# A change to a kernel

A Trainium2 kernel in Tile. Each change is traced through the code before it is run; then its result is given, and at the end why.

## The inputs

From the reference program:

~~~python
D_MODEL = 1024
BATCH = 1
SEQ = 256
DEPTH = 2
GRID_W = 64
CTX_LEN = 256
EPS = 1e-6
DEEPNORM_ALPHA = (2 * DEPTH) ** 0.25
DEEPNORM_BETA = (8 * DEPTH) ** -0.25
RET_HEADS = 8
RET_DK = 64
RET_DV = 128
RET_CHUNK = 128
RET_W = RET_HEADS * RET_DV
ATT_HEADS = 16
ATT_KV_HEADS = 4
ATT_DH = 64
ATT_W = ATT_HEADS * ATT_DH
Q_BLOCK = 128
ROPE_THETA = 10000.0
CONV_CH = 1024
CONV_K = 31
N_EXPERTS = 64
TOP_K = 8
N_GROUPS = 8
TOPK_GROUPS = 4
D_EXPERT = 256
D_SHARED = 256
ROUTED_SCALE = 2.5
MOE_BLOCK = 128
N_BRANCHES = 3
SPLIT_SIZES = (RET_HEADS * RET_DK, RET_HEADS * RET_DK, RET_W, RET_W,
               ATT_W, ATT_KV_HEADS * ATT_DH, ATT_KV_HEADS * ATT_DH,
               2 * CONV_CH, N_BRANCHES * D_MODEL)
D_IN = sum(SPLIT_SIZES)
kernel_name = 'hybrid_dit_retention_gqa_conformer_moe'
~~~

The reference program's inputs, by name, type and shape:

~~~text
x: float32 [1, 256, 1024]
c: float32 [1, 1024]
ctx: float32 [1, 256, 1024]
c_ctx: float32 [1024]
w_ada: float32 [2, 1024, 6144]
b_ada: float32 [2, 6144]
w_in: float32 [2, 1024, 9728]
ret_decay_logit: float32 [2, 2, 8]
att_q_norm: float32 [2, 64]
att_k_norm: float32 [2, 64]
conv_dw: float32 [2, 31, 1024]
conv_db: float32 [2, 1024]
conv_ln_g: float32 [2, 1024]
conv_ln_b: float32 [2, 1024]
w_ret_o: float32 [2, 1024, 1024]
w_att_o: float32 [2, 1024, 1024]
w_conv_o: float32 [2, 1024, 1024]
w_out: float32 [2, 1024, 1024]
ln1_g: float32 [2, 1024]
ln1_b: float32 [2, 1024]
w_router: float32 [2, 1024, 64]
router_bias: float32 [2, 64]
w_exp_gate: float32 [2, 64, 1024, 256]
w_exp_up: float32 [2, 64, 1024, 256]
w_exp_down: float32 [2, 64, 256, 1024]
w_sh_gate: float32 [2, 1024, 256]
w_sh_up: float32 [2, 1024, 256]
w_sh_down: float32 [2, 256, 1024]
ln2_g: float32 [2, 1024]
ln2_b: float32 [2, 1024]
~~~

## The kernel

This version passes the check below. Parts that the changes do not touch are left out, as marked.

~~~python
import numpy as np
from contextlib import ExitStack, contextmanager
import concourse.bass as bass
import concourse.tile as tile
from concourse import mybir
from concourse.bass import ds
from concourse.hw_specs import get_activation_tables
F32 = mybir.dt.float32
FR = mybir.dt.float32r
BF = mybir.dt.bfloat16
I32 = mybir.dt.int32
AF = mybir.ActivationFunctionType
OP = mybir.AluOpType
AX = mybir.AxisListType
PSUM = bass.MemoryType.PSUM
DRAM = bass.MemoryType.DRAM
D = 1024
T = 256
L = 2
EPS = 1e-6
# ... lines 21 to 28 stand in the diff
            44, 44, 40, 40, 36, 36, 36, 32, 32, 32, 28, 28, 28, 20],
        1: [144, 124, 112, 108, 104, 100, 88, 88, 84, 80, 76, 76, 64, 64, 64, 60, 60, 56, 52, 52, 52, 48, 44, 44, 40, 40, 40,
            40, 40, 40, 36, 36, 36, 36, 36, 32, 32, 32, 28, 28, 28, 28, 28, 24, 24, 24, 24, 20, 20, 20, 20, 20, 20, 16,
            16, 16, 16, 16, 16, 12, 12, 12, 12, 8]}
def spread(caps):
    kind = [(c > 64) + (c > 128) for c in caps]
    return sorted(range(NE), key=lambda s: ((kind[:s].count(kind[s]) + 0.5) / kind.count(kind[s]), s))
def blocks(cap):
    return [cap] if cap <= 128 else [128, cap - 128]
_C = {}
# ... lines 39 to 45 stand in the diff
S_RQ, S_RK, S_RV, S_RG, S_AQ, S_AK, S_AV, S_CU, S_GT = 0, 2, 4, 8, 12, 16, 17, 18, 26
def body(ctx, tc, A, out, dbg=None):
    nc = tc.nc
    pe, act, dve, pool, sp = nc.tensor, nc.scalar, nc.vector, nc.gpsimd, nc.sync
    def mkpool(name, bufs, space=None):
        kw = {} if space is None else {"space": space}
        return ctx.enter_context(tc.tile_pool(name=name, bufs=bufs, **kw))
    consts = mkpool("consts", 1)
    wk = mkpool("work", 2)
    ps = mkpool("psum", 1, PSUM)
    dr = mkpool("dram", 1, DRAM)
    def dump(name, ap):
        if dbg is not None and name in dbg:
            sp.dma_start(dbg[name], ap)
    nchunk = [0]
    def hilo(hi, lo, src, eng=dve):
        act.activation(hi, src, AF.Copy)
        eng.tensor_tensor(lo, src, hi, op=OP.subtract)
    WP, turns = [], {"raw": 0, "parts": 0}
    share = [0]
    @contextmanager
    def split_on_pool(every):
        share.append(share[0])
        share[0] = every
        yield
        share[0] = share.pop()
    @contextmanager
    def weight_pool(name, raw, parts, own=False):
        with tc.tile_pool(name=name, bufs=1, reuse_waits="tile") as p:
            WP.append(dict(pool=p, raw=raw, parts=parts, own=own))
            yield
            WP.pop()
# ... lines 78 to 86 left out
    def load(ap):
        p, n = buffer("raw")
        w = p.tile([128, 2048], F32, name="raw", tag="raw", bufs=n)
        sp.dma_start(w, ap)
        return w
    def piece(w, j, nk):
        p, n = buffer("parts")
        hi, lo = (p.tile([128, 1024], FR, name=z, tag=z, bufs=n) for z in ("whi", "wlo"))
        nchunk[0] += 1
        hilo(hi, lo, w[:, j * 1024:j * 1024 + 1024], pool if share[0] and nchunk[0] % share[0] == 0 else dve)
        return tuple(z.rearrange("p (k n) -> p k n", k=nk) for z in (hi, lo))
# ... lines 98 to 102 left out
    def w_ada(l, j):
        return A["w_ada"][l * 24 + j]
    cv = consts.tile([128, 8, 2], F32, name="cv")
    sp.dma_start(cv, A["cond"].rearrange("p (k n) -> p k n", k=8))
    FIRST = (0, 4, 1, 5, 2, 6, 3, 7)
# ... lines 108 to 110 left out
    first = [load(w_ada(0, j)) for j in FIRST[:2]]
    cst = consts.tile([128, NCONST], F32, name="cst")
    sp.dma_start(cst, A["consts"])
    bT_ada = consts.tile([128, L, 6, 8], F32, name="bT_ada")
# ... lines 115 to 117 left out
    for t in range(4):
        rows.append(wk.tile([128, D], F32, name="row", tag="row", bufs=4))
        sp.dma_start(rows[t], A["tokens"][t * 128:t * 128 + 128])
    first += [load(w_ada(0, j)) for j in FIRST[4:]]
    def C(n, p=128):
        o, w = _C[n]
        return cst[:p, o:o + w]
    ident = C("ident")
# ... lines 126 to 139 left out
    def banks(*which):
        mms.append(which)
        yield
        mms.pop()
    def bank(tag="mm", bufs=1):
        if tag == "mm":
            mm_turn[mms[-1]] = i = mm_turn.get(mms[-1], -1) + 1
            tag = f"mm{mms[-1][i % len(mms[-1])]}"
        return ps.tile([128, 512], F32, name=tag, tag=tag, bufs=bufs)
    def mm(o, a, b, start, stop):
        ops = []
        for x, y in zip(a, b):
            ops += [(x[0], y[0]), (x[0], y[1])]
            if len(x) == 2:
# ... lines 154 to 168 stand in the diff
    def rsqrt(o, var, n):
        act.activation(o, var, AF.Ln, bias=eps[:o.shape[0]], scale=n)
        act.activation(o, o, AF.Exp, scale=-0.5)
    act.activation(cv, cv, AF.Silu)
    modrow = dr.tile([L, 6, 16, 128], F32, name="modrow")
    modT = consts.tile([128, L, 6, 8, 2], F32, name="modT")
    for m in (1, 4):
        dve.tensor_scalar(bT_ada[:, :, m], bT_ada[:, :, m], 1.0, None, op0=OP.add)
# ... lines 177 to 209 stand in the diff
        return t
    def mod_b(P, l, m, who, bufs=1):
        t = P.tile([128, D], F32, name=f"mod{m}", tag=f"mod{m}", bufs=bufs)
        ap = modrow[l:l + 1, m].rearrange("o (k w) c -> o w k c", w=2)[:, who]
        sp.dma_start(t.rearrange("p (k c) -> p k c", c=128), ap.to_broadcast([128, 8, 128]))
        return t
    lg = consts.tile([128, L * 16], F32, name="lg")
# ... lines 217 to 219 left out
    act.activation(e_, t_, AF.Exp, scale=-1.0)
# ... lines 221 to 231 left out
    lgx = consts.tile([128, 3, L * 8], F32, name="lgx")
    lg4 = lg.rearrange("p (l w h) -> p l w h", l=L, w=2)
    lgo = lgx.rearrange("p i (l h) -> p i l h", l=L)
    dve.tensor_scalar(lgo[:, 0], lg4[:, :, 1], -1.0, None, op0=OP.mult)
    dve.tensor_scalar(lgo[:, 1], lg4[:, :, 0], 256.0, None, op0=OP.mult)
# ... lines 237 to 243 stand in the diff
        return wk.tile([128, 512], F32, name=name, tag="act", bufs=3)
    def pool_of(name, side=None):
        return tc.tile_pool(name=name, bufs=1, reuse_waits="tile", side=side)
    def after_norm(l, m, ln):
        f = wk.tile([128, 2, 8, 2], F32, name="fuse", tag="fuse", bufs=1)
        g, b = (lnT[:, ln + i, :, None].to_broadcast([128, 8, 2]) for i in range(2))
        dve.tensor_tensor(f[:, 0], modT[:, l, m + 1], g, op=OP.mult)
# ... lines 251 to 253 left out
    def enter(x, w, mod, hi, lo, halves=(0, 1)):
        for c in halves:
# ... lines 256 to 260 left out
            for k in range(4):
                ks = slice(k * 128, k * 128 + 128)
                f, b = (z[:, 4 * c + k, w:w + 1] for z in mod)
                act.activation(h_[:, ks], p[:, ks], AF.Identity, bias=b, scale=f)
            hilo(hi[:, 4 * c:4 * c + 4], lo[:, 4 * c:4 * c + 4], h_.rearrange("p (k n) -> p k n", k=4))
    def enter_mix(x, t, mod, halves=(0, 1)):
        ts = slice(t * 128, t * 128 + 128)
        enter(x, t // 2, mod, hb[:, 0:8, ts], hb[:, 8:16, ts], halves)
    def row(name):
# ... lines 270 to 284 stand in the diff
        NQ = 512 if l == 0 else T
        NT = NQ // 128
        NS = NQ // T
        def wi(s):
            return ready.pop((l, s), None) or slab(A["w_in"][l * 38 + s])
        def wo(i, s):
            return slab(A["w_o"][(l * 4 + i) * 4 + s])
        def projT(w, n):
            o = [bank(), bank()]
            for h in range(2):
                for c in range(2):
                    mm(o[c][:, :n], [tuple(z[:, k, c * 128:c * 128 + 128] for z in w[h]) for k in range(4)],
                       [tuple(z[:, :n] for z in hT[4 * h + k]) for k in range(4)], h == 0, h == 1)
            return o
        def proj(w, src, nt):
            o = [bank().rearrange("p (a b) -> p a b", a=2) for _ in range(nt // 2)]
            for t in range(nt):
                for h in range(2):
# ... lines 303 to 334 stand in the diff
                        for c in range(2):
                            mm(b[c][:, :NQ], [tuple(z[:, k, c * 128:c * 128 + 128] for z in w[h]) for k in range(4)],
                               [bT[4 * h + k] for k in range(4)], h == 0, h == 1)
                    for i in range(2):
                        if len(merged) < 8:
                            if i == 0:
                                mg = row("mg")
                            m = mg[:, i * NQ:i * NQ + NQ]
                            dve.tensor_tensor(m, b[i][:, :NQ], sg[i], op=OP.mult)
                            merged.append(m)
                        else:
# ... lines 346 to 351 stand in the diff
                    bT = newT()
                    for p in retention(l, P, NQ, NS, NT, lambda s, nt: proj(wi(s), hT, nt),
# ... lines 354 to 368 stand in the diff
        st = wk.tile([128, 2, 6], F32, name="bst", tag="bst")
        mv = wk.tile([128, 2], F32, name="mv", tag="mv")
        for i in range(2):
            dve.bn_stats(st[:, i], x_[:, i * 512:i * 512 + 512])
        dve.bn_aggr(mv, st)
# ... lines 374 to 384 left out
        dve.tensor_scalar(y.bitcast(I32), v.bitcast(I32), 1, None, op0=OP.logical_shift_right)
# ... lines 386 to 391 left out
    def conv(l, P, NQ, NS, proj_t, newT):
# ... lines 393 to 396 left out
        def conv_tile(t):
            pa, pg = proj_t(t)
            sg = actt("sg")[:, :NQ]
# ... lines 400 to 431 left out
        def conv_out(bT):
            for t in range(8):
                hilo(bT[t][0], bT[t][1], ys[t])
            return bT
        return conv_tile, conv_norm, conv_out
    def retention(l, P, NQ, NS, NT, proj_r, proj_t, bT):
        delta = C("delta").rearrange("p (j i) -> p j i", j=2)
# ... lines 439 to 457 left out
        for half in range(2):
# ... lines 459 to 473 left out
            for pr in range(2):
                vb = proj_r(S_RV + half * 2 + pr, 4)
                vh, vl = (wk.tile([128, 4, 256], FR, name=n, tag="row", bufs=4) for n in ("vh", "vl"))
                for i in range(2):
                    h = lambda z: z.rearrange("p a (h e) -> p a h e", h=2)
                    vs, vc = P.tile([128, 2, 2], F32, name="vs", tag="vs", bufs=2), actt("vc").rearrange("p (a b) -> p a b", a=2)
# ... lines 480 to 485 left out
                for hh in range(2):
                    rgs.append(P.tile([128, NQ], F32, name="rg", tag="rg", bufs=2))
                    act.activation(rgs[hh], gt[hh][:, :NQ], AF.Silu)
                ln_exp_set()
                for hh in range(2):
                    head = half * 4 + pr * 2 + hh
# ... lines 492 to 496 left out
                    for w in range(NS):
                        qs = slice(w * T, w * T + T)
                        pairs = [(0, ml), (1, mx)] if w == 0 else [(1, ml)]
                        for ip, (kp, mk) in enumerate(pairs):
                            s_p = bank("tr", 2)
# ... lines 502 to 509 left out
                            vs = slice(hh * 128, hh * 128 + 128)
# ... lines 511 to 513 left out
                    sq = actt("sq")[:, :NQ]
                    act.activation(sq, yp[:, :NQ], AF.Square)
                    vp = bank("aux", 2)
                    pe.matmul(vp[:, :NQ], mean_e, sq, start=True, stop=True)
                    rs = actt("rs")[:, :NQ]
                    rsqrt(rs, vp[:, :NQ], 1.0)
                    dve.tensor_tensor(y, yp[:, :NQ], rs, op=OP.mult)
# ... lines 521 to 608 stand in the diff
        NS = NT // 2
        caps = CAPS[l]
        seq = spread(caps)
        with pool_of(f"moe{l}") as K, ExitStack() as es:
            def keep(name, shape, dt=F32):
                return K.tile(shape, dt, name=name)
            eid = keep("eid", [1, 64], I32)
# ... lines 616 to 626 left out
            mT = [(hb[:, k, :NQ], hb[:, 8 + k, :NQ]) for k in range(8)]
# ... lines 628 to 637 left out
            sc, sel, m, gate = (rt(n, [128, NT, 64]) for n in ("sc", "sel", "m", "gate"))
            mb = rt("mb", [128, NT, 64], BF)
            gateT = rt("gateT", [64, NQ])
            def choose(t):
# ... lines 642 to 663 left out
                dve.tensor_scalar(gm, gm, 1.0, BIG, op0=OP.subtract, op1=OP.mult)
                dve.tensor_tensor(sel8, sel8, kept, op=OP.add)
                dve.max(et, sel[:, t])
                dve.match_replace(m[:, t], et, sel[:, t], BIG)
                dve.tensor_tensor(m[:, t], m[:, t], sel[:, t], op=OP.not_equal)
                dve.tensor_copy(mb[:, t], m[:, t])
                dve.tensor_tensor(gate[:, t], sc[:, t], m[:, t], op=OP.mult)
# ... lines 671 to 679 stand in the diff
                for i in range(2):
                    mm(o, [xh(4 * h + 2 * i + k) for k in range(2)], [tuple(z[:, k] for z in w[i]) for k in range(2)],
                       h == 0 and i == 0, h == 1 and i == 1)
            def swiglu(o, b, n):
                sg = K.tile([128, 256], F32, name="sgl", tag="sgl", bufs=2)
                act.activation(sg[:n], b[:n, 0:256], AF.Silu)
                dve.tensor_tensor(o[:n], b[:n, 256:512], sg[:n], op=OP.mult)
# ... lines 687 to 727 left out
            def put(t, c, o):
                if c == 0:
                    ysh[t] = row("ysh")
                act.activation(ysh[t][:, c * 512:c * 512 + 512], o, AF.Copy)
                if c == 1:
                    act.dma_start(yd[t * 128:t * 128 + 128], ysh[t])
            def shared(*tiles):
# ... lines 735 to 737 left out
                for t in tiles:
                    steps[0](t)
                    with split_on_pool(1):
                        steps[1](t)
            steps = []
            xr = {}
            with split_on_pool(0):
                w = [slab(A["w_o"][(l * 4 + 3) * 4 + s]) for s in range(4)]
                for t in range(NT):
                    if t % 2 == 0:
# ... lines 748 to 762 stand in the diff
                    enter(x, t // 2, mod, h2T[t][0], h2T[t][1])
                    if t == NT - 1:
                        for u in range(NT // 2):
# ... lines 766 to 769 left out
            cp = bank("aux", 2)
            for t in range(NT):
# ... lines 772 to 777 stand in the diff
            dve.tensor_scalar(key, key, kcol, None, op0=OP.is_gt)
            dve.tensor_reduce(rank, key, axis=AX.X, op=OP.add)
            perm = rt("perm", [64, 64])
            dve.tensor_scalar(perm, C("iota", 64)[:, 0:64], rank, None, op0=OP.is_equal)
            ep = bank("aux", 2)
            pe.matmul(ep[0:1, 0:64], C("eid", 64), perm, start=True, stop=True)
# ... lines 784 to 861 left out
                dve.tensor_scalar(fx[:, :m], tab[:, :m, 1], -1.0, C("dummy"), op0=OP.add, op1=OP.mult)
# ... lines 863 to 923 left out
            if not gather:
# ... lines 925 to 927 left out
                E = es.enter_context(pool_of(f"slots{l}"))
# ... lines 929 to 940 left out
            def turned(xg, rows_):
                n = 64 if rows_ <= 64 else rows_
                xt = [slot() for _ in range(2 if n == 64 else 4)]
                for c in range(2):
                    p = bank("tr", 2)
                    for k in range(4):
                        pe.transpose(p[:, k * rows_:k * rows_ + rows_],
                                     xg[:rows_, (4 * c + k) * 128:(4 * c + k) * 128 + 128], ident[:rows_, :rows_])
                    pv = p[:, :4 * rows_].rearrange("p (k n) -> p k n", k=4)
                    if n == 64:
                        hilo(xt[c][:, :, 0:rows_], xt[c][:, :, 64:64 + rows_], pv)
                    else:
                        hilo(xt[c][:, :, :n], xt[2 + c][:, :, :n], pv)
                if n == 64:
                    return lambda k: (xt[k // 4][:, k % 4],)
                return lambda k: (xt[k // 4][:, k % 4, :n], xt[2 + k // 4][:, k % 4, :n])
# ... lines 957 to 1063 left out
                    def add(t, c, o):
                        cs = slice(c * 512, c * 512 + 512)
                        dve.scalar_tensor_tensor(acc[t][:, cs], o, gcol[:, t:t + 1], acc[t][:, cs],
                                                 op0=OP.mult, op1=OP.add)
# ... lines 1068 to 1086 left out
            E = es.enter_context(pool_of(f"hidden{l}"))
# ... lines 1088 to 1126 left out
            with pool_of(f"post{l}") as P:
# ... lines 1128 to 1132 left out
                def add(t, eng):
                    eng.tensor_tensor(fs[t], fs[t], g5[t // 2], op=OP.mult)
                    dve.scalar_tensor_tensor(xs[t], xs[t], ALPHA, fs[t], op0=OP.mult, op1=OP.add)
                def leave(t, eng):
                    dve.tensor_tensor(xs[t], xs[t], gb, op=OP.mult)
                    eng.tensor_tensor(xs[t], xs[t], bb, op=OP.add)
                    act.dma_start((xd if l + 1 < L else out)[t * 128:t * 128 + 128], xs[t])
# ... lines 1140 to 1176 left out
                if l + 1 < L:
                    with tc.high_priority(offset=-100):
                        for t in range(NT):
                            leave(t, pool)
    xT = start.enter_context(pool_of("tokens")).tile([128, 8, 512], F32, name="xT")
    for t in range(4):
        for c in range(2):
            p = bank("tr", 2)
# ... lines 1185 to 1191 stand in the diff
            ws = slice(w * T, w * T + T)
            f, b = (modT[:, 0, m, k, w:w + 1] for m in (1, 0))
            act.activation(hb[:, k, ws], xT[:, k, ws], AF.Identity, bias=b, scale=f)
            dve.tensor_scalar(h_[:, ws], xT[:, k, ws], f, b, op0=OP.mult, op1=OP.add)
        dve.tensor_tensor(hb[:, 8 + k], h_, hb[:, k], op=OP.subtract)
    with pool_of("start") as P:
        z = P.tile([128, D], F32, name="z0")
# ... lines 1199 to 1201 left out
    for l in range(L):
        with weight_pool(f"w_mix{l}", l, l):
            merged = mix(l)
        moe(l, merged, A["tokens"] if l == 0 else xd)
def constants():
    c = np.zeros((128, NCONST), np.float32)
    def put(n, v):
        o, w = _C[n]
        c[:, o:o + w] = v
# ... lines 1211 to 1217 left out
    f32 = np.float32
    inv = (f32(10000.0) ** (-np.arange(16, dtype=f32) / f32(16))).astype(f32)
    t = np.arange(T)
    r_, c_ = (t // 64).astype(f32), (t % 64).astype(f32)
    ang = np.concatenate([r_[:, None] * inv, c_[:, None] * inv], 1).astype(f32)
    put("cos", np.cos(ang).reshape(2, 128, 32).transpose(1, 0, 2).reshape(128, 64))
    put("sin", np.sin(ang).reshape(2, 128, 32).transpose(1, 0, 2).reshape(128, 64))
# ... lines 1225 to 1230 stand in the diff
    g = {k: np.asarray(v) for k, v in i.items()}
    def slabs(w):
        l, d, n = w.shape
        return w.reshape(l, 8, 128, n // 256, 256).transpose(0, 3, 2, 1, 4).reshape(l * (n // 256), 128, 2048)
    a = {}
    a["consts"] = constants()
    a["tokens"] = np.concatenate([g["x"][0], g["ctx"][0]], 0)
# ... lines 1238 to 1244 left out
    ao = g["w_att_o"].reshape(L, 2, 2, 4, 64, D).transpose(0, 1, 3, 2, 4, 5).reshape(L, D, D)
# ... lines 1246 to 1263 left out
def kernel(**inputs):
# ... lines 1265 to 1268 left out
    A = {k: nc.dram_tensor(f"in_{k}", v.shape, mybir.dt.from_np(v.dtype), kind="ExternalInput").ap() for k, v in a.items()}
# ... lines 1270 to 1274 left out
~~~

## The check

Each version is built for the chip and then run in the instruction-level simulator with its race detector on. The run must end, and the outputs must be finite and agree with the reference within bounds. A version can fail by a data race, a semaphore race, a deadlock, NaN or inf, wrong values, a read of memory that it has not written, or a refusal by the build. The simulator fills memory that was never written with NaN and refuses most reads of bytes that still belong to an earlier tile. Tile gives a tile its slot at its first write; tiles of one tag take their slots in the order in which the code first writes them, while other ready work may be reordered; a deadlock over slots is found when the kernel is built.

## Change 1, to the kernel above

~~~diff
--- before.py
+++ after.py
@@ -21,8 +21,10 @@
 ALPHA = (2 * L) ** 0.25
 NE = 64
 BIG = 3.0e38
-CONV_BACK, QUERY_BACK = 300, 350
-SHARE = {"ret": (1, 1), "att": (2, 2)}
+CONV_BACK = 300
+HEAD = 2
+ADA = {(0, 0): 2, (0, 2): 2, (0, 1): 0, (1, 0): 1, (1, 1): 0, (1, 2): 0}
+SHARE = {"ret": (1, 1), "att": (1, 2)}
 LN_EXP = list(get_activation_tables("")).index("natural_log_exp_and_others")
 CAPS = {0: [240, 204, 168, 164, 160, 152, 148, 144, 140, 128, 124, 120, 120, 116, 112, 112, 108, 104, 100, 100, 92, 92, 88,
             88, 88, 88, 80, 76, 64, 64, 64, 64, 64, 64, 64, 64, 64, 64, 60, 60, 56, 56, 56, 48, 48, 48, 48, 48, 44, 44,
@@ -39,7 +41,7 @@
 _off = 0
 for _n, _w in (("ident", 128), ("iota", 128), ("tok", 4),
                ("eid", 1), ("caps0", 64), ("caps1", 64), ("cos", 64), ("sin", 64),
-               ("delta", 512), ("dummy", 1)):
+               ("delta", 512), ("sel", 2), ("dummy", 1)):
     _C[_n] = (_off, _w)
     _off += _w
 NCONST = _off
@@ -154,15 +156,6 @@
                 ops.append((x[1], y[0]))
         for i, (l_, r_) in enumerate(ops):
             pe.matmul(o, l_, r_, start=start and i == 0, stop=stop and i == len(ops) - 1)
-    def rsqrt_small(P, o, var, n):
-        v, a = (P.tile(list(o.shape), F32, name=z, tag="rs_" + z, bufs=2) for z in ("v", "a"))
-        dve.tensor_scalar(v, var, n, EPS, op0=OP.mult, op1=OP.add)
-        dve.tensor_scalar(o.bitcast(I32), v.bitcast(I32), 1, None, op0=OP.logical_shift_right)
-        dve.tensor_scalar(o.bitcast(I32), o.bitcast(I32), -1.0, 1597463007.0, op0=OP.mult, op1=OP.add)
-        for _ in range(3):
-            dve.tensor_tensor(a, o, o, op=OP.mult)
-            dve.scalar_tensor_tensor(a, a, -0.5, v, op0=OP.mult, op1=OP.mult)
-            dve.scalar_tensor_tensor(o, a, 1.5, o, op0=OP.add, op1=OP.mult)
     def ln_exp_set():
         tc.keep_in_program_order(act.add_instruction(mybir.InstLoadActFuncSet(
             name=nc.get_next_instruction_name(), engine=mybir.EngineType.Activation, act_func_set_id=LN_EXP, ins=[], outs=[])))
@@ -177,33 +170,50 @@
     lnT = consts.tile([128, L * 4, 8], F32, name="lnT")
     sp.dma_start(lnT, A["lnT"].rearrange("p (i k) -> p i k", k=8))
     hb = consts.tile([128, 16, 512], FR, name="hb")
-    def ada(l, chunks, loaded=()):
-        done, last = {}, []
-        def modulation(j, r):
-            m, k0 = j // 4, 2 * (j % 4)
+    cv2 = consts.tile([128, 8, 4], FR, name="cv2")
+    hilo(cv2[:, :, 0:2], cv2[:, :, 2:4], cv)
+    done, rows_of = {}, []
+    def modulation(l, j, r):
+        m, k0 = j // 4, 2 * (j % 4)
+        q = bank("aux", 2)
+        for i in range(2):
+            n = r.shape[0]
+            pe.matmul(q[:, 2 * i:2 * i + 2], r[:, i * 128:i * 128 + 128], C("sel", 4)[:n], start=True, stop=True)
+        dve.tensor_tensor(modT[:, l, m, k0:k0 + 2], q[:, :4].rearrange("p (a b) -> p a b", a=2),
+                          bT_ada[:, l, m, k0:k0 + 2, None].to_broadcast([128, 2, 2]), op=OP.add)
+        done[l, m] = done.get((l, m), 0) + 1
+        if m > 1 and done[l, m] == 4:
             q = bank("aux", 2)
-            for i in range(2):
-                pe.transpose(q[:, 2 * i:2 * i + 2], r[:, i * 128:i * 128 + 128], ident[:2, :2])
-            dve.tensor_tensor(modT[:, l, m, k0:k0 + 2], q[:, :4].rearrange("p (a b) -> p a b", a=2),
-                              bT_ada[:, l, m, k0:k0 + 2, None].to_broadcast([128, 2, 2]), op=OP.add)
-            done[m] = done.get(m, 0) + 1
-            if m > 1 and done[m] == 4:
-                q = bank("aux", 2)
-                pe.transpose(q[:16, :128], modT[:, l, m].rearrange("p k w -> p (k w)"), ident)
-                s = wk.tile([16, 128], F32, name="modr", tag="modr")
-                act.activation(s, q[:16, :128], AF.Copy)
-                act.dma_start(modrow[l, m], s)
-        for i, j in enumerate(chunks):
-            w = loaded[i] if i < len(loaded) else load(w_ada(l, j))
-            p = bank()
-            r = wk.tile([2, 256], F32, name="adarow", tag="adarow", bufs=4)
+            pe.transpose(q[:16, :128], modT[:, l, m].rearrange("p k w -> p (k w)"), ident)
+            s = wk.tile([16, 128], F32, name="modr", tag="modr")
+            act.activation(s, q[:16, :128], AF.Copy)
+            act.dma_start(modrow[l, m], s)
+    def ada(l, j, w=None, split=True):
+        w = load(w_ada(l, j)) if w is None else w
+        p = bank()
+        n = 4 if split else 2
+        r = wk.tile([4, 256], F32, name="adarow", tag="adarow", bufs=4)[:n]
+        if split:
+            w = [piece(w, i, 4) for i in range(2)]
+            for k in range(8):
+                wh, wl = (z[:, k % 4] for z in w[k // 4])
+                pe.matmul(p[:4, :256], cv2[:, k], wh, start=k == 0, stop=False)
+                pe.matmul(p[:2, :256], cv2[:, k, 0:2], wl, start=False, stop=k == 7)
+        else:
             for k in range(8):
                 pe.matmul(p[:2, :256], cv[:, k], w[:, k * 256:k * 256 + 256], start=k == 0, stop=k == 7)
-            act.activation(r, p[:2, :256], AF.Copy)
-            for c in last:
-                modulation(*c)
-            last = [(j, r)]
-        modulation(*last[0])
+        act.activation(r, p[:n, :256], AF.Copy)
+        last_modulation()
+        rows_of.append((l, j, r))
+    def last_modulation():
+        while rows_of:
+            modulation(*rows_of.pop())
+    later = [(0, j) for j in range(8, 24)] + [(1, j) for j in FIRST] + [(1, j) for j in range(8, 24)]
+    def some(n):
+        for _ in range(min(n, len(later))):
+            ada(*later.pop(0))
+            if not later:
+                last_modulation()
     def bcast(P, ap, name, bufs=1):
         t = P.tile([128, D], F32, name=name, tag=name, bufs=bufs)
         sp.dma_start(t, ap.to_broadcast([128, D]))
@@ -237,7 +247,7 @@
     dve.tensor_scalar(lgo[:, 2], lg4[:, :, 1], 256.0, None, op0=OP.mult)
     h2d = dr.tile([512, D], F32, name="h2d")
     yd = dr.tile([512 + 128, D], F32, name="yd")
-    gd = dr.tile([2, 8, 128, 512], F32, name="gd")
+    gd = dr.tile([8, 128, 512], F32, name="gd")
     xd = dr.tile([512, D], F32, name="xd")
     x1d = dr.tile([512, D], F32, name="x1d")
     def actt(name):
@@ -270,15 +280,19 @@
         return wk.tile([128, D], F32, name=name, tag="row", bufs=4)
     h4 = lambda z: z.rearrange("p a (h e) -> p a h e", e=64)
     def rope(P, o, src):
+        for _ in rope_steps(P, o, src, dve):
+            pass
+    def rope_steps(P, o, src, eng):
         nh = src.shape[2]
         c_ = cosT[:, :, None, :].to_broadcast([128, 2, nh, 32])
         s__ = sinT[:, :, None, :].to_broadcast([128, 2, nh, 32])
         x1, x2 = src[:, :, :, 0:32], src[:, :, :, 32:64]
         for o_, y1, y2, op in ((o[:, :, :, 0:32], c_, s__, OP.subtract), (o[:, :, :, 32:64], s__, c_, OP.add)):
-            tmp = P.tile([128, 2, nh, 32], F32, name="rtmp", tag="rtmp", bufs=2)
-            dve.tensor_tensor(o_, x1, y1, op=OP.mult)
-            dve.tensor_tensor(tmp, x2, y2, op=OP.mult)
-            dve.tensor_tensor(o_, o_, tmp, op=op)
+            tmp = P.tile([128, 2, nh, 32], F32, name="rtmp", tag="rtmp", bufs=1)
+            eng.tensor_tensor(o_, x1, y1, op=OP.mult)
+            eng.tensor_tensor(tmp, x2, y2, op=OP.mult)
+            eng.tensor_tensor(o_, o_, tmp, op=op)
+            yield
     ready = {}
     def mix(l):
         hT = [(hb[:, k], hb[:, 8 + k]) for k in range(8)]
@@ -303,32 +317,34 @@
                     mm(o[t // 2][:, t % 2], [tuple(z[:, t * 128:t * 128 + 128] for z in src[4 * h + k]) for k in range(4)],
                        [tuple(z[:, k] for z in w[h]) for k in range(4)], h == 0, h == 1)
             return o
-        merged, early = [], set()
+        merged = []
         with pool_of(f"mix{l}") as M:
             def newT():
                 return [tuple(M.tile([128, NQ], FR, name="bT", tag="bT", bufs=16) for _ in range(2)) for _ in range(8)]
-            def gates(br, s, ahead=False):
+            def gates(br, s):
                 gate = projT(wi(S_GT + br * 4 + s), NQ)
                 sg = []
                 for i in range(2):
                     sg.append(actt("sg")[:, :NQ])
-                    act.activation(sg[i], gate[i][:, :NQ], AF.Copy if ahead else AF.Sigmoid)
-                    if ahead:
-                        act.dma_start(gd[br, 2 * s + i, :, :NQ], sg[i])
-                        early.add((br, s))
+                    act.activation(sg[i], gate[i][:, :NQ], AF.Sigmoid)
                 return sg
+            def keep_gate(s, gate):
+                sg = actt("sg")[:, :NQ]
+                act.activation(sg, gate[:, :NQ], AF.Copy)
+                sp.dma_start(gd[s, :, :NQ], sg)
             def merge(br, bT, between=None):
                 for s in range(4):
                     if between and s == 3:
                         between()
-                    if (br, s) in early:
+                    if br == 1:
                         sg = []
                         for i in range(2):
                             sg.append(actt("sg")[:, :NQ])
-                            act.dma_start(sg[i], gd[br, 2 * s + i, :, :NQ])
+                            act.dma_start(sg[i], gd[2 * s + i, :, :NQ])
                             act.activation(sg[i], sg[i], AF.Sigmoid)
                     else:
                         sg = gates(br, s)
+                        some(ADA[l, br])
                     w = wo(br, s)
                     b = [bank(), bank()]
                     for h in range(2):
@@ -346,6 +362,7 @@
                             m = merged[2 * s + i]
                             dve.tensor_tensor(sg[i], b[i][:, :NQ], sg[i], op=OP.mult)
                             (dve if br == 1 and s == 3 else pool).tensor_tensor(m, m, sg[i], op=OP.add)
+                    some(ADA[l, br])
             with pool_of(f"conv{l}") as PC:
                 conv_tile, conv_norm, conv_out = conv(l, PC, NQ, NS, lambda t: projT(wi(S_CU + t), NQ), newT)
                 with pool_of(f"ret{l}") as P, split_on_pool(SHARE["ret"][l]):
@@ -354,15 +371,12 @@
                                        lambda s: projT(wi(s), NQ), bT):
                         conv_tile(2 * p)
                         conv_tile(2 * p + 1)
+                with weight_pool(f"w_merge{l}", *((2, 3), (0, 0))[l]), split_on_pool(3):
                     merge(0, bT, conv_norm)
-                merge(2, conv_out(newT()))
+                    merge(2, conv_out(newT()))
             with pool_of(f"att{l}") as P, split_on_pool(SHARE["att"][l]):
                 bT = newT()
-                for p in attention(l, P, NQ, NS, NT, lambda s, nt: proj(wi(s), hT, nt), bT):
-                    ada(l, range(8 + 4 * p, 12 + 4 * p))
-                    if l == 0:
-                        ada(1, FIRST[2 * p:2 * p + 2])
-                    gates(1, p, True)
+                attention(l, P, NQ, NS, NT, bT, hT, keep_gate)
                 merge(1, bT)
         return merged
     def stats(x_):
@@ -521,88 +535,257 @@
                     dve.tensor_tensor(y, y, rgs[hh], op=OP.mult)
                     hilo(bT[head][0], bT[head][1], y)
                 yield half * 2 + pr
-    def attention(l, P, NQ, NS, NT, proj_r, bT):
+    def attention(l, P, NQ, NS, NT, bT, hT, keep_gate):
         nrm = P.tile([128, 2, 64], F32, name="nrm")
         sp.dma_start(nrm.rearrange("p a e -> p (a e)"), A["qk_norm"][l:l + 1].to_broadcast([128, 128]))
         dve.tensor_scalar(nrm[:, 0], nrm[:, 0], 0.125, None, op0=OP.mult)
-        def heads(s, nt, which):
-            bs = [h4(b) for b in proj_r(s, nt)]
+        def heads_steps(bs, which, z):
+            bs = [h4(b) for b in bs]
             nb = len(bs)
-            z = P.tile([128, 4, 256], F32, name="z", tag="z", bufs=2)
             zn = P.tile([128, 512], F32, name="P", tag="P", bufs=4).rearrange("p (a n) -> p a n", a=2)
             ss, rr = (P.tile([128, 2, 2, 4], F32, name=n, tag=n, bufs=2) for n in ("ss", "rr"))
-            for i, b in enumerate(bs):
-                sq = actt("sq").rearrange("p (a h e) -> p a h e", a=2, h=4)
-                act.activation(sq, b, AF.Square)
+            sqs = []
+            for b in bs:
+                sqs.append(actt("sq").rearrange("p (a h e) -> p a h e", a=2, h=4))
+                act.activation(sqs[-1], b, AF.Square)
+            yield
+            for i, sq in enumerate(sqs):
                 dve.tensor_reduce(ss[:, i], sq, axis=AX.X, op=OP.add)
-            rsqrt_small(P, rr[:, :nb], ss[:, :nb], 1.0 / 64)
+            v, y = ss[:, :nb], rr[:, :nb]
+            dve.tensor_scalar(v, v, 1.0 / 64, EPS, op0=OP.mult, op1=OP.add)
+            act.activation(y, v, AF.Ln)
+            act.activation(y, y, AF.Exp, scale=-0.5)
+            yield
+            a = P.tile([128, 2, 2, 4], F32, name="ra", tag="ra", bufs=2)[:, :nb]
+            dve.tensor_tensor(a, y, y, op=OP.mult)
+            dve.scalar_tensor_tensor(a, a, -0.5, v, op0=OP.mult, op1=OP.mult)
+            dve.scalar_tensor_tensor(y, a, 1.5, y, op0=OP.add, op1=OP.mult)
             for i, (b, o) in enumerate(zip(bs, (zn, z[:, 2:4]))):
                 o = h4(o)
                 dve.tensor_tensor(o, b, rr[:, i, :, :, None].to_broadcast([128, 2, 4, 64]), op=OP.mult)
                 pool.tensor_tensor(o, o, nrm[:, which, None, None, :].to_broadcast([128, 2, 4, 64]), op=OP.mult)
-            rope(P, h4(z[:, 0:2]), h4(zn))
-            return z
-        def turned(z, pr, nt, n, tag, bufs):
-            p = bank("tr", 2)
+            yield
+            yield from rope_steps(P, h4(z[:, 0:2]), h4(zn), pool if l == 0 else dve)
+            if l == 0:
+                yield
+                yield
+        halves = (slice(0, 64), slice(64, 128))
+        def turned(p, z, pr, nt):
             for t in range(nt):
                 pe.transpose(p[:, t * 128:t * 128 + 128], z[:, t, pr * 128:pr * 128 + 128], ident)
-            hi = P.tile([128, n], FR, name=tag, tag=tag, bufs=bufs)
-            lo = P.tile([128, n], FR, name=tag, tag=tag, bufs=bufs)
-            hilo(hi, lo, p[:, :n])
-            return hi, lo
-        z = heads(S_AK, 4, 1)
-        kT = [turned(z, g, 4, 512, "akT", 4) for g in range(2)]
-        vb = proj_r(S_AV, 4)
-        vh = P.tile([128, 4, 256], FR, name="avh")
-        vl = P.tile([128, 4, 256], FR, name="avl")
-        for i in range(2):
-            hilo(vh[:, 2 * i:2 * i + 2], vl[:, 2 * i:2 * i + 2], vb[i])
-        def queries(s):
-            z = heads(S_AQ + s, NT, 0)
-            return [turned(z, pr, NT, NQ, "aqT", 8) for pr in range(2)]
-        qT = {0: queries(0)}
-        for s in range(4):
-            g = s // 2
+            return p[:, :nt * 128]
+        def keys(p, z, g):
+            p = turned(p, z, g, 4)
+            kd = [P.tile([128, 512], FR, name="akd", tag="akd", bufs=4) for _ in halves]
+            kl = P.tile([128, 512], FR, name="akl", tag="akl", bufs=2)
+            for own in range(2):
+                for half in (own, 1 - own):
+                    act.activation(kd[own][halves[half]], p[halves[own]], AF.Copy)
+                dve.tensor_tensor(kl[halves[own]], p[halves[own]], kd[own][halves[own]], op=OP.subtract)
+            return kd, kl
+        kT, qT = [], {}
+        vv = P.tile([128, 4, 4, 128], FR, name="avv")
+        def queries(p, z, pr):
+            p = turned(p, z, pr, NT)
+            qs = [P.tile([128, NQ], FR, name="aqT", tag="aqT", bufs=8) for _ in halves]
+            for own, q in enumerate(qs):
+                hilo(q[halves[own]], q[halves[1 - own]], p[halves[own]])
+            return qs
+        steps = [(2 * s + pr, w, hh, qt) for s in range(4) for pr in range(2) for w in range(NS)
+                 for hh in range(2) for qt in range(2)]
+        sps, sts, prs, tps, pts, obs, outs = {}, {}, {}, {}, {}, {}, {}
+        def scores(i):
+            pair, w, hh, qt = steps[i]
+            nk = 4 if w == 0 else 2
+            qs = slice(w * T + qt * 128, w * T + qt * 128 + 128)
+            s_p = sps[i] = bank("aux", 2)[:, :nk * 128]
+            q, (kd, kl), own = qT[pair // 2][pair % 2][hh][:, qs], kT[pair // 4], halves[hh]
+            pe.matmul(s_p, q, kd[hh][:, 512 - nk * 128:], start=True, stop=False)
+            pe.matmul(s_p, q[own], kl[own, 512 - nk * 128:], start=False, stop=True)
+        def largest(i):
+            st = sts[i] = P.tile([128, 2], F32, name="st", tag="st", bufs=6)
+            dve.tensor_reduce(st[:, 0:1], sps[i], axis=AX.X, op=OP.max, negate=True)
+        def exps(i):
+            st, s_p = sts[i], sps.pop(i)
+            prs[i] = P.tile([128, 512], F32, name="P", tag="P", bufs=4)[:, :s_p.shape[1]]
+            act.activation(prs[i], s_p, AF.Exp, bias=st[:, 0:1], accum_out=st[:, 1:2])
+        def shares(i):
+            st = sts.pop(i)
+            dve.reciprocal(st[:, 1:2], st[:, 1:2])
+            if i % 2:
+                act.activation(prs[i], prs[i], AF.Copy, scale=st[:, 1:2])
+            else:
+                dve.tensor_scalar(prs[i], prs[i], st[:, 1:2], None, op0=OP.mult)
+        def turn(i):
+            tps[i], pr_ = bank("tr", 2), prs.pop(i)
+            for j in range(pr_.shape[1] // 128):
+                pe.transpose(tps[i][:, j * 128:j * 128 + 128], pr_[:, j * 128:j * 128 + 128], ident)
+        def parts_of(i):
+            w, qt = steps[i][1], steps[i][3]
+            nk = 4 if w == 0 else 2
+            return [z[:, :nk, qt * 128:qt * 128 + 128] for z in pts[i // 2]] + [
+                tps[i][:, :nk * 128].rearrange("p (j q) -> p j q", q=128)]
+        def high(i):
+            if i % 2 == 0:
+                pts[i // 2] = [P.tile([128, 4, T], FR, name=n, tag=n, bufs=2) for n in ("pth", "ptl")]
+            hi, _, x = parts_of(i)
+            act.activation(hi, x, AF.Copy)
+        def low(i):
+            hi, lo, x = parts_of(i)
+            dve.tensor_tensor(lo, x, hi, op=OP.subtract)
+            tps.pop(i)
+        def values(i):
+            pair, w, hh, _ = steps[i]
+            nk = 4 if w == 0 else 2
+            if hh == 0:
+                with banks(0):
+                    obs[i // 4] = bank().rearrange("p (a b) -> p a b", a=2)
+            for k in range(nk):
+                for z_, pt in enumerate(pts[i // 2]):
+                    pe.matmul(obs[i // 4][:, hh], vv[:, 4 - nk + k, 2 * (pair // 4) + hh], pt[:, k],
+                              start=k + z_ == 0, stop=k + z_ == nk)
+            pts.pop(i // 2)
+        def others(i):
+            outs[i] = P.tile([128, 2, T], F32, name="ao")
+            for hh, own in enumerate(halves):
+                act.activation(outs[i][own, 0], obs[i // 4][halves[1 - hh], hh], AF.Copy)
+        def combine(i):
+            for hh, own in enumerate(halves):
+                dve.tensor_tensor(outs[i][own, 1], obs[i // 4][own, hh], outs[i][own, 0], op=OP.add)
+        def leave(i):
+            pair, w, _, _ = steps[i]
+            hilo(*(z[:, w * T:w * T + T] for z in bT[pair]), outs.pop(i)[:, 1])
+        slabs = "k0 v0 q0 q1 g0 q2 q3 g1 g2 g3" if NS > 1 else "k0 q0 q1 v0 q2 q3 g0 g1 g2 g3"
+        slabs = [(z[0], int(z[1])) for z in slabs.split()]
+        first = dict(k=S_AK, v=S_AV, q=S_AQ, g=S_GT + 4)
+        src = [A["w_in"][l * 38 + first[kind] + x] for kind, x in slabs]
+        n_raw, n_parts = (sum(w[k] for w in WP) for k in ("raw", "parts"))
+        raws, parts, chains, held = [], [], ([], []), set()
+        at = dict(block=0, used=0, bank=0, spent=0)
+        def split_some(upto=0):
+            while len(parts) < max(upto, min(at["used"] + n_parts, len(parts) + 1, 2 * len(src))):
+                while len(raws) < min(len(src), len(parts) // 2 + n_raw):
+                    raws.append(load(src[len(raws)]))
+                parts.append(piece(raws[len(parts) // 2], len(parts) % 2, 4))
+                if len(parts) >= upto:
+                    break
+        def free_bank(chain=False):
+            while True:
+                n = at["bank"]
+                free = [b for b in ((0, 1, 2, 3)[n:] if n < 4 else [1 + (n + i) % 3 for i in range(3)]) if b not in held]
+                if len(free) > (not chain and n > 3 and len(chains[0]) > 0):
+                    break
+                yield 0
+            at["bank"] += 1
+            held.add(free[0])
+            return free[0], bank(f"mm{free[0]}")
+        def let(mine):
+            held.difference_update(b for b, _ in mine)
+        def halves_of(mine):
+            return [o.rearrange("p (a b) -> p a b", a=2) for _, o in mine]
+        def normalised(mine, which):
+            z = P.tile([128, 4, 256], F32, name="z", tag="z", bufs=1)
+            for n, _ in enumerate(heads_steps(halves_of(mine), which, z)):
+                if n == 2:
+                    let(mine)
+                yield
+            return z
+        def after_k(_, mine):
+            z = yield from normalised(mine, 1)
+            for g in range(2):
+                b, p = yield from free_bank(True)
+                kT.append(keys(p, z, g))
+                held.remove(b)
+                yield
+        def after_v(_, mine):
+            for i, vb in enumerate(halves_of(mine)):
+                for own in range(2):
+                    hi, lo = (vv[:, 2 * i:2 * i + 2, own::2, halves[half]] for half in (own, 1 - own))
+                    hilo(hi, lo, vb.rearrange("p t (g h e) -> p t g h e", g=2, h=2)[:, :, :, own])
+                yield
+            let(mine)
+        def after_q(s, mine):
+            z = yield from normalised(mine, 0)
+            while at["block"] < (s - 1) * len(steps) // 4:
+                yield
+            qs = []
             for pr in range(2):
-                qh, ql = qT[s][pr]
+                b, p = yield from free_bank(True)
+                qs.append(queries(p, z, pr))
+                held.remove(b)
                 if pr == 0:
-                    with tc.high_priority(offset=-QUERY_BACK), banks(1, 2, 3):
-                        if s < 3:
-                            qT[s + 1] = queries(s + 1)
-                        yield s
-                dst = bT[2 * s + pr]
-                for w in range(NS):
-                    k0 = 0 if w == 0 else 2
-                    nk = 4 - k0
-                    with banks(0):
-                        ob = bank().rearrange("p (a b) -> p a b", a=2)
-                    for hh in range(2):
-                        o = 64 * hh
-                        pth = P.tile([128, 4, T], FR, name="pth", tag="pth", bufs=2)
-                        ptl = P.tile([128, 4, T], FR, name="ptl", tag="ptl", bufs=2)
-                        for qt in range(2):
-                            qs = slice(w * T + qt * 128, w * T + qt * 128 + 128)
-                            s_p = bank("aux", 2)[:, :nk * 128]
-                            mm(s_p, [(qh[o:o + 64, qs], ql[o:o + 64, qs])],
-                               [tuple(z_[o:o + 64, k0 * 128:512] for z_ in kT[g])], True, True)
-                            st = P.tile([128, 2], F32, name="st", tag="st", bufs=4)
-                            dve.tensor_reduce(st[:, 0:1], s_p, axis=AX.X, op=OP.max, negate=True)
-                            pr_ = P.tile([128, 512], F32, name="P", tag="P", bufs=4)[:, :nk * 128]
-                            act.activation(pr_, s_p, AF.Exp, bias=st[:, 0:1], accum_out=st[:, 1:2])
-                            dve.reciprocal(st[:, 1:2], st[:, 1:2])
-                            dve.tensor_scalar(pr_, pr_, st[:, 1:2], None, op0=OP.mult)
-                            tp = bank("tr", 2)
-                            for j in range(nk):
-                                pe.transpose(tp[:, j * 128:j * 128 + 128], pr_[:, j * 128:j * 128 + 128], ident)
-                            hilo(pth[:, :nk, qt * 128:qt * 128 + 128], ptl[:, :nk, qt * 128:qt * 128 + 128],
-                                 tp[:, :nk * 128].rearrange("p (j q) -> p j q", q=128))
-                        vs = slice(g * 128, g * 128 + 128)
-                        mm(ob[:, hh], [(vh[:, k0 + k, vs], vl[:, k0 + k, vs]) for k in range(nk)],
-                           [(pth[:, k], ptl[:, k]) for k in range(nk)], True, True)
-                    for hh in range(2):
-                        o = 64 * hh
-                        qs = slice(w * T, w * T + T)
-                        hilo(dst[0][o:o + 64, qs], dst[1][o:o + 64, qs], ob[o:o + 64, hh])
+                    yield
+            qT[s] = qs
+        def after_g(s, mine):
+            for i in range(2):
+                keep_gate(2 * s + i, mine[i][1])
+                let(mine[i:i + 1])
+                yield
+        after = dict(k=after_k, v=after_v, q=after_q, g=after_g)
+        unit = 640
+        def project():
+            for n, (kind, x) in enumerate(slabs):
+                mine = []
+                if kind != "g":
+                    for t in range(4 if kind in "kv" else NT):
+                        if t % 2 == 0:
+                            mine.append((yield from free_bank()))
+                        o = halves_of(mine)[-1][:, t % 2]
+                        for h in range(2):
+                            split_some(2 * n + h + 1)
+                            for k in range(0, 4, 2):
+                                mm(o, [tuple(z[:, t * 128:t * 128 + 128] for z in hT[4 * h + k + a]) for a in range(2)],
+                                   [tuple(z[:, k + a] for z in parts[2 * n + h]) for a in range(2)],
+                                   h == 0 and k == 0, h == 1 and k == 2)
+                                yield unit
+                else:
+                    for h in range(2):
+                        split_some(2 * n + h + 1)
+                        for c in range(2):
+                            if h == 0:
+                                mine.append((yield from free_bank()))
+                            for k in range(4):
+                                mm(mine[c][1][:, :NQ], [tuple(z[:, k, c * 128:c * 128 + 128] for z in parts[2 * n + h])],
+                                   [tuple(z[:, :NQ] for z in hT[4 * h + k])], h == 0 and k == 0, h == 1 and k == 3)
+                                yield unit * NQ // 512
+                        at["used"] = 2 * n + h + 1
+                at["used"] = 2 * n + 2
+                chains[kind in "vg"].append(after[kind](x, mine))
+        units = project()
+        total = sum(16 * unit * (512 if kind in "kv" else NQ) // 512 for kind, _ in slabs)
+        def fill_to(x):
+            while at["spent"] < x:
+                u = next(units, None)
+                if not u:
+                    return
+                at["spent"] += u
+        def go_on():
+            for chain in chains:
+                if chain and next(chain[0], chain) is chain:
+                    chain.pop(0)
+        with tc.manual_schedule():
+            ln_exp_set()
+            with split_on_pool(0):
+                while 0 not in qT:
+                    fill_to(at["spent"] + HEAD * unit)
+                    split_some()
+                    go_on()
+            n, head = len(steps), at["spent"]
+            line = [(0, scores, 1), (0, None, 1), (6, values, 2), (3, turn, 1), (4, high, 1), (7, others, 4),
+                    (1, largest, 1), (1, exps, 1), (2, shares, 1), (5, low, 1), (7, combine, 4), (8, leave, 4), (0, go_on, 0)]
+            for t in range(n + 9):
+                at["block"] = t + 1
+                for lag, do, every in line:
+                    i = t - lag
+                    if do is None:
+                        fill_to(head + (total - head) * (t + 1) / n)
+                        split_some()
+                    elif every == 0:
+                        go_on()
+                    elif 0 <= i < n and i % every == every - 1:
+                        do(i)
+            while any(chains):
+                go_on()
     def moe(l, merged, x_src):
         NT = 4 if l == 0 else 2
         NQ = NT * 128
@@ -671,9 +854,6 @@
                 dve.tensor_reduce(gsum, gate[:, t], axis=AX.X, op=OP.add)
                 dve.reciprocal(gsum, gsum)
                 dve.tensor_scalar(gate[:, t], gate[:, t], 2.5, gsum, op0=OP.mult, op1=OP.mult)
-                p = bank("tr", 2)
-                pe.transpose(p[:64, :128], gate[:, t], ident)
-                act.activation(gateT[:, t * 128:t * 128 + 128], p[:64, :128], AF.Copy)
             def weights(src, j):
                 return chunk(src[:, j * 2048:j * 2048 + 2048], 2)
             def halves_gu(w, h, o, xh):
@@ -748,15 +928,17 @@
                         g2 = mod_b(R, l, 2, t // 2)
                     x = xr[t] = row("xr")
                     sp.dma_start(x, x_src[t * 128:t * 128 + 128])
-                    o = [bank(), bank()]
-                    for s in range(4):
-                        for h in range(2):
-                            mm(o[s // 2][:, s % 2 * 256:s % 2 * 256 + 256],
-                               [tuple(z[:, t * 128:t * 128 + 128] for z in mT[4 * h + k]) for k in range(4)],
-                               [tuple(z[:, k] for z in w[s][h]) for k in range(4)], h == 0, h == 1)
-                    for c in range(2):
-                        cs = slice(c * 512, c * 512 + 512)
-                        y = actt("yo")
+                    n = 256 if t == 0 else 512
+                    o = [bank()[:, :n] for _ in range(D // n)]
+                    steps_ = [(s, h) for h in range(2) for s in range(4)] if t == 0 else np.ndindex(4, 2)
+                    for s, h in steps_:
+                        f = s * 256
+                        mm(o[f // n][:, f % n:f % n + 256],
+                           [tuple(z[:, t * 128:t * 128 + 128] for z in mT[4 * h + k]) for k in range(4)],
+                           [tuple(z[:, k] for z in w[s][h]) for k in range(4)], h == 0, h == 1)
+                    for c in range(D // n):
+                        cs = slice(c * n, c * n + n)
+                        y = actt("yo")[:, :n]
                         dve.tensor_tensor(y, o[c], g2[:, cs], op=OP.mult)
                         dve.scalar_tensor_tensor(x[:, cs], x[:, cs], ALPHA, y, op0=OP.mult, op1=OP.add)
                     norm(x)
@@ -772,6 +954,10 @@
                 pe.matmul(cp[:, 0:64], ones_b, mb[:, t], start=t == 0, stop=t == NT - 1)
             for t in range(NT):
                 pe.matmul(cp[:64, 64:65], mb[:, t], ones_b[:, 0:1], start=t == 0, stop=t == NT - 1)
+            p = bank("tr", 2)
+            for t in range(NT):
+                pe.transpose(p[:64, t * 128:t * 128 + 128], gate[:, t], ident)
+            act.activation(gateT, p[:64, :NQ], AF.Copy)
             key, kcol, rank = rt("key", [64, 64]), rt("kcol", [64, 1]), rt("rank", [64, 1])
             dve.scalar_tensor_tensor(key, cp[:64, 0:64], 64.0, C("iota", 64)[:, 0:64], op0=OP.mult, op1=OP.subtract)
             dve.scalar_tensor_tensor(kcol, cp[:64, 64:65], 64.0, C("eid", 64), op0=OP.mult, op1=OP.subtract)
@@ -1185,7 +1371,9 @@
             for k in range(4):
                 pe.transpose(p[:, k * 128:k * 128 + 128], rows[t][:, (4 * c + k) * 128:(4 * c + k) * 128 + 128], ident)
             dve.tensor_copy(xT[:, 4 * c:4 * c + 4, t * 128:t * 128 + 128], p.rearrange("p (k n) -> p k n", k=4))
-    ada(0, FIRST, first)
+    for j, w in zip(FIRST, first):
+        ada(0, j, w, False)
+    last_modulation()
     for k in range(8):
         h_ = actt("h_")
         for w in range(2):
@@ -1225,6 +1413,10 @@
     j = (np.arange(2)[None, :, None] * 128 + p[:, None, None])
     i = np.arange(256)[None, None, :]
     put("delta", (i - j).reshape(128, 512))
+    sel = np.zeros((128, 2))
+    sel[[0, 2], 0] = 1
+    sel[[1, 3], 1] = 1
+    put("sel", sel)
     put("dummy", 512 + p[:, None])
     return c
 def pack(i):
~~~

### Trace

1. Hunks in order.
 - Constants: `QUERY_BACK` goes, `HEAD` and `ADA` are new, `SHARE` changes, and `sel` adds two columns to `cst`.
 - `rsqrt_small` is removed.
 - `ada` is rewritten with `cv2`, a 4-row `adarow`, `rows_of`, `later` and `some`.
 - `gd` loses its branch axis.
 - `rope` becomes `rope_steps`, with `rtmp` at bufs=1.
 - `mix` gets `keep_gate`, calls to `some`, and a pool `w_merge`.
 - `attention` becomes a software pipeline under `tc.manual_schedule()`, using tags `akd`, `akl`, `aqT`, `P`, `st`, `pth`, `ptl`, `ao` and banks `aux`, `tr`, `mm0`-`mm3`.
 - `moe`: gate transposes are batched, and the tile 0 projection uses four banks.

2. Split `ada`. `cv2[:, k]` holds hi in columns 0-1 and lo in 2-3, and is written after the Silu on `cv`. The product with `wh` fills rows 0-3; `p[:2, :256]` adds hi times `wl`. Only k=0's first matmul starts, so it clears the bits once and later writes add. `sel` has ones at rows 0,2 and 1,3, so `modulation` sums hi and lo rows; with n=2 its first two rows are an identity. Nothing reads rows 2-3 of an unsplit `adarow`, because `[:n]` cuts them.

3. Is every modulation made in time? `later` holds 16+8+16 = 40. Layer 0 branch 0 takes 2 at each of 8 calls = 16, and branch 2 another 16; layer 1 branch 0 takes 8. Layer 0 is consumed before its `moe`; layer 1's m=0,1 fall in layer 0 branch 2, and the last call flushes through `if not later: last_modulation()`. The pending (0,23) row is flushed by the next `ada`. Closed.

4. `gd`. Branch 1 alone reads `gd[2 * s + i, :, :NQ]`; `keep_gate(2 * s + i, ...)` writes the same index from slab `S_GT + 4 + s`. The tensor is a Tile DRAM tile, so the read is ordered behind the write, provided all four g slabs are emitted (step 7).

5. Score algebra. `kd[own]` has k_hi in both halves; q has hi in its own half and lo in the other, so K=128 gives (q_hi+q_lo)k_hi, and `q[own]` times `kl[own]` adds q_hi k_lo. Tags: `akd` 4 tiles for 4 slots, `akl` 2 for 2. A row-tile clash between the K=128 and K=64 matmuls? The Trainium skill's tensor engine page says matmuls start and complete in program order, and its PSUM page reports the error for different row tiles of one tiling mode; a full-height matmul followed by a 64-row one is not that case.

6. Values. `vv[:, t, 2g+own]` gets hi in half own and lo in the other, four head indices with both halves, all 128 columns written. Group flags: start at k+z=0, stop at k+z=nk. Head hh=0 finishes before hh=1 starts in the same bank. `others` moves the foreign half to the own partitions, and `combine` takes one PSUM input and one SBUF input there. DVE therefore never has two PSUM inputs. The pool rope operands are all SBUF.

7. Are `qT` and `vv` ready when `scores` and `values` index them? In `after_q` the kept context line makes `if pr == 0: yield`, so a layer 1 q chain takes 5+2 = 7 turns.
 - Layer 1 head: k fills turns 1-8, its chain runs 9-16, and q0 and q1 hold banks 2 and 3. q0's chain runs 17-23. v stalls at 17-19, then spends 8 units at 20-23. Head = 40 of 96 units, leaving 1.75 per block.
 - q1's chain runs t=0..6; pair 2 needs it at t=8.
 - v gets its second bank at t=3, is appended at t=4 and written by t=5; `values(1)` runs at t=7.
 - q2 ends its 16th unit at t=8, is appended at t=9 and ends at t=15; `scores(16)` is at t=16.
 - q3 ends at t=22, needed at 24.
 - Layer 0: chains take 9 turns; head 60 of 160, 1.5625 per block. q1 ends t=10 (needed 16), q2 t=31 (needed 32), q3 t=41 (needed 48).
 At t=n-1 the target equals `total`; at t=n it exceeds it, so the last g is appended and drained by the `go_on` calls of the following blocks. Tight, but every lookup finds its entry.

8. `aqT` has 8 slots, 4 per s. q2 reuses q0's; `at["block"] < (s - 1) * len(steps) // 4` holds it until block 16 in layer 0, which is set at t=15 with `scores(15)` already emitted. Order holds.

9. Other rings, by block.
 - `aux` 2: `scores(t)` reuses t-2, whose `exps` came at t-1.
 - `P` 4: each probability tile lives from t=i+1 to i+3, leaving one slot for `zn`.
 - `pth` 2: pair i//2 is consumed at i+7, its slot wanted at i+8.
 - `mm0`: a new `obs` at i+6, the old `combine` at i+5.
 - `act` 3: two `sq` plus one gate.
 - `z` 1: chains on `chains[0]` run one at a time.

10. `tr` 2: at t the line runs `turn(t-3)` before `low(t-5)`, and the latter still reads the tile of two turns ago. Three tiles are named for two slots. Does that close a cycle? PE's turn waits on DVE's low(t-5). Low needs high(t-5), issued at t-1, and ahead of it on DVE stand `largest(t-1)` and `shares(t-2)`, needing scores(t-1) and exps(t-2), all earlier on PE and ACT. No path leads back to that turn, so engines in their own order proceed. If the manual schedule instead forces one global order at slot allocation, the build would stop at t=5; no printed line shows its semantics. The line list is grouped PE, then ACT, then DVE, which fits per-engine order, but this stays the main doubt.

11. `split_some`: raw x loads only when raw x-n_raw is fully split, and pieces stay within `at["used"] + n_parts`. The rotation in `buffer` is left out.

12. `moe`: for t=0, `o[s]` is its own bank, so h-outer order keeps four separate groups; otherwise s-outer keeps two groups in a bank sequential. The default bank list is unseen. The batched `p[:64, :NQ]` fits 512 columns, and `gate` is complete where `mb` already is.

13. Weighing: arithmetic, indices and readiness close. The riskiest access is `turn` reusing a `tr` slot before `low` is emitted; it closes at run time because low depends only on earlier PE work. A pass is forecast, with a slot deadlock at build the leading alternative.

Verdict before the run: it passes the check (chance of passing: 66 in 100).

### Result

The version passed the check.

## Why change 1 passed

A near version deadlocked:

~~~text
DeadlockException: Deadlock detected!
Tile xr_8294 (needed by I-8295, InstDMACopy from kernel.py::921) is waiting for a slot of tag 'row' of pool 'work' (bufs=4); all of that tag's slots are held by mg_3355, mg_3619, mg_3883, mg_4209.
Tile fuse_16777 (needed by I-16778, InstTensorTensor from kernel.py::260) is waiting for a slot of tag 'fuse' (without tag= or offset=, a tile's tag is its name) of pool 'work' (bufs=1); all of that tag's slots are held by fuse_8231.
Tile tr_6132 (needed by I-6133, InstMatmult from kernel.py::577) is waiting for a slot of tag 'tr' (without tag= or offset=, a tile's tag is its name) of pool 'psum' (bufs=2); all of that tag's slots are held by tr_6091, tr_6121.
[cut]
~~~

From that version to this one (the hunks that bear on the fault; 6 others are left out):

~~~diff
--- before.py
+++ after.py
@@ -572,11 +571,10 @@
                 yield
         halves = (slice(0, 64), slice(64, 128))
-        def turned(z, pr, nt):
-            p = bank("tr", 2)
+        def turned(p, z, pr, nt):
             for t in range(nt):
                 pe.transpose(p[:, t * 128:t * 128 + 128], z[:, t, pr * 128:pr * 128 + 128], ident)
             return p[:, :nt * 128]
-        def keys(z, g):
-            p = turned(z, g, 4)
+        def keys(p, z, g):
+            p = turned(p, z, g, 4)
             kd = [P.tile([128, 512], FR, name="akd", tag="akd", bufs=4) for _ in halves]
             kl = P.tile([128, 512], FR, name="akl", tag="akl", bufs=2)
@@ -588,11 +586,9 @@
         kT, qT = [], {}
         vv = P.tile([128, 4, 4, 128], FR, name="avv")
-        def split_queries(z):
-            qs = []
-            for pr in range(2):
-                p = turned(z, pr, NT)
-                qs.append([P.tile([128, NQ], FR, name="aqT", tag="aqT", bufs=8) for _ in halves])
-                for own, q in enumerate(qs[pr]):
-                    hilo(q[halves[own]], q[halves[1 - own]], p[halves[own]])
+        def queries(p, z, pr):
+            p = turned(p, z, pr, NT)
+            qs = [P.tile([128, NQ], FR, name="aqT", tag="aqT", bufs=8) for _ in halves]
+            for own, q in enumerate(qs):
+                hilo(q[halves[own]], q[halves[1 - own]], p[halves[own]])
             return qs
         steps = [(2 * s + pr, w, hh, qt) for s in range(4) for pr in range(2) for w in range(NS)
@@ -674,11 +670,14 @@
                 if len(parts) >= upto:
                     break
-        def free_bank():
-            b = (0, 1, 2, 3)[at["bank"]] if at["bank"] < 4 else 1 + (at["bank"] - 4) % 3
-            while b in held:
+        def free_bank(chain=False):
+            while True:
+                n = at["bank"]
+                free = [b for b in ((0, 1, 2, 3)[n:] if n < 4 else [1 + (n + i) % 3 for i in range(3)]) if b not in held]
+                if len(free) > (not chain and n > 3 and len(chains[0]) > 0):
+                    break
                 yield 0
             at["bank"] += 1
-            held.add(b)
-            return b, bank(f"mm{b}")
+            held.add(free[0])
+            return free[0], bank(f"mm{free[0]}")
         def let(mine):
             held.difference_update(b for b, _ in mine)
@@ -708,9 +709,17 @@
             while at["block"] < (s - 1) * len(steps) // 4:
                 yield
-            qT[s] = split_queries(z)
+            qs = []
+            for pr in range(2):
+                b, p = yield from free_bank(True)
+                qs.append(queries(p, z, pr))
+                held.remove(b)
+                if pr == 0:
+                    yield
+            qT[s] = qs
         def after_g(s, mine):
-            keep_gate(s, [o for _, o in mine])
-            let(mine)
-            yield
+            for i in range(2):
+                keep_gate(2 * s + i, mine[i][1])
+                let(mine[i:i + 1])
+                yield
         after = dict(k=after_k, v=after_v, q=after_q, g=after_g)
         unit = 640
~~~

The place most easily broken is a query chain's transpose inside the software pipeline. At the end of each `t`, `go_on` runs after `low(t-5)`. The two `tr` slots then belong to `turn(t-4)` and `turn(t-3)`, whose `low` calls are emitted at t+1 and t+2.

The near version's `turned` took `p = bank("tr", 2)` there. Its transpose on PE needed `low(t-4)` on DVE. The `hilo` subtract for that transpose was emitted at `t`, so in DVE's order it stood ahead of `low(t-4)` and waited for the transpose: a cycle.

The message fits: `tr_6132`, an `InstMatmult` from kernel.py::577, finds both slots held by `tr_6091` and `tr_6121`. In the near version that line is the `pe.transpose` of `turned`. That the two holders are probability turns is likely; the message does not say so. The `row` and `fuse` waits probably follow from it.

The passing version takes the tile by `b, p = yield from free_bank(True)`, from a bank not in `held`, and releases it by `held.remove(b)`. After the first four claims, other claims must leave one bank free while `chains[0]`, the k and q chains, is not empty. `tr` is left to `turn` in this phase, whose reuse needs only ACT and DVE work that depends on earlier PE work. That a slot is held until its last reader fits the message; that each engine keeps its emitted order under `tc.manual_schedule()` is read from how the code uses it, as no printed line states it.

On a chip. No chip run of this version is shown, and a pass in the simulator leaves that open.

The trace in hindsight. Step 10 decided it and reached the right tag: `turn` reusing `tr` does not close a cycle. It omitted the decisive neighbour, the chain transposes run by `go_on`, and step 9 lists no `mm1` to `mm3` reuse, so the line that keeps them off `tr` was never named.

Step 10 is false in "grouped PE, then ACT, then DVE": the list puts `largest` (DVE) before `exps` (ACT).

The recounts hold: 40 of 96 and 60 of 160 units, 1.75 and 1.5625 per block, and the q chain ends in step 7. One wording there is false: q2 of layer 1 has 8 units, so "its 16th unit" is the 16th unit since the head. The pass settles step 10's doubt about one global order at slot allocation. Steps 11 and 12 rest partly on left-out lines (`buffer`, the default bank list).

To carry over. When a software pipeline under `tc.manual_schedule()` keeps all of a PSUM tag's slots live across emitted iterations, check every helper run between iterations for a tile of that same tag: if its reader is emitted on the same engine ahead of the reader that frees the slot, the build deadlocks.
